# A change to a kernel

A Trainium2 kernel in raw Bass. Each change is traced through the code before it is run; then its result is given, and at the end why.

## The inputs

From the reference program:

~~~python
D_MODEL = 1024
BATCH = 1
SEQ = 128
DEPTH = 4
DEC_BATCH = 1
DEC_SEQ = 128
PAST_LEN = 128
GRID_W = 64
N_MIXERS = 3
N_DN = (DEPTH + 2) // 3
N_SC = (DEPTH + 1) // 3
N_NA = DEPTH // 3
N_DENSE = (DEPTH + 1) // 2
N_MOE = DEPTH // 2
DN_DK = 128
DN_DV = 128
DN_HEADS = D_MODEL // DN_DK
DN_CONV = 3
DN_CHUNK = 64
SC_CONV = 3
NA_HD = 64
NA_HEADS = D_MODEL // NA_HD
WIN_H = 8
WIN_W = 16
NA_QB = WIN_W
NA_KB = 2 * WIN_W
D_FF = 2816
N_EXPERTS = 8
TOP_K = 2
D_FF_EXPERT = 1408
EPS = 1e-6
NEG_INF = -1e30
kernel_name = "hybrid_diffusion_trunk_step"
~~~

The reference program's inputs, by name, type and shape:

~~~text
x_prompt: float32 [1, 128, 1024]
x_sample: float32 [1, 128, 1024]
state_dn: float32 [1, 2, 2, 8, 128, 128]
cache_na_k: float32 [1, 1, 16, 128, 64]
cache_na_v: float32 [1, 1, 16, 128, 64]
c: float32 [1, 1024]
c_ctx: float32 [1024]
ada_w: float32 [4, 1024, 6144]
ada_b: float32 [4, 6144]
norm_mix: float32 [4, 1024]
norm_ffn: float32 [4, 1024]
dn_w_in: float32 [2, 1024, 4096]
dn_w_ab: float32 [2, 1024, 32]
dn_conv: float32 [2, 3, 3072]
dn_a_log: float32 [2, 2, 8]
dn_dt_bias: float32 [2, 2, 8]
dn_norm: float32 [2, 128]
dn_w_out: float32 [2, 1024, 1024]
sc_w_in: float32 [1, 1024, 3072]
sc_conv: float32 [1, 3, 1024]
sc_w_out: float32 [1, 1024, 1024]
na_w_qkv: float32 [1, 1024, 3072]
na_q_norm: float32 [1, 64]
na_k_norm: float32 [1, 64]
na_rpb: float32 [1, 16, 15, 31]
na_w_out: float32 [1, 1024, 1024]
ff_w_gu: float32 [2, 1024, 5632]
ff_w_down: float32 [2, 2816, 1024]
moe_router: float32 [2, 1024, 8]
moe_w_gu: float32 [2, 8, 1024, 2816]
moe_w_down: float32 [2, 8, 1408, 1024]
~~~

## The kernel

This version passes the check below. Parts that the changes do not touch are left out, as marked.

~~~python
from contextlib import ExitStack
import numpy as np
import concourse.bass as bass
from concourse import mybir
ALU = mybir.AluOpType
ACT = mybir.ActivationFunctionType
AX = mybir.AxisListType
F32 = mybir.dt.float32
P = 128
DM = 1024
KC = DM // P
T = 128
NT = 2 * T
DEPTH = 4
H = 8
# ... lines 16 to 34 left out
KIND = ["dn", "sc", "na", "dn"]
C_ID, C_ONE, C_TF, C_TB, C_BLK, C_NAM, C_IDC, C_LEV = 0, 128, 256, 384, 512, 640, 768, 832
# ... lines 37 to 60 left out
            x = C_LEV + (2 * l + d) * HB
            c[:, x:x + HB] = m[1 - d if l == 0 else d]
    c[:, C_RK:C_RK + NE * NE] = (np.arange(NE)[:, None] > np.arange(NE)[None, :]).reshape(-1)
    return c
N_IN = {"dn": 16, "sc": 12, "na": 12}
ADA_K, ADA_T = KC, 3
ADA_N = ADA_K * ADA_T
EARLY, GATES, CORE, NA_IN, NA_GATES = 8, 16, 48, 8, 16
def sequence(l):
# ... lines 70 to 76 stand in the diff
        for i, u in enumerate(units):
            mixed.append(u)
            if 1 <= i <= NA_IN:
                mixed.append(late[i - 1])
        units = mixed + late[NA_IN:]
    return units + [("out", i) for i in range(4)]
class Plan:
    def __init__(self):
        self.first, self.slot, self.before, self.arrived = [], [], [], []
        self.scratch, self.scratch_before, self.moe_slot, self.moe_before = {}, {}, {}, {}
        self.ada = {}
        holder, landed, ptr, held, k = [None] * SLOTS, [0] * SLOTS, 0, [], 0
        def add(n, dmas):
            nonlocal ptr
            for _ in range(n):
# ... lines 92 to 99 left out
        for l in range(DEPTH):
            f = {"in": {}, "out": {}}
            if KIND[l] != "sc":
# ... lines 103 to 106 left out
                self.scratch_before[l] = ("moe" if any(k == "moe" for k, _ in kinds) else
                                          max([m for _, m in kinds], default=None))
# ... lines 109 to 125 left out
PLAN = Plan()
DN_LAYERS = [l for l in range(DEPTH) if KIND[l] == "dn"]
def trunk(nc, a, outs):
    y_p, y_s, new_dn, new_k, new_v = outs
    with ExitStack() as ctx:
        def sb(name, shape):
            return ctx.enter_context(nc.sbuf_tensor(name, shape, F32))
        def sem(name):
            return ctx.enter_context(nc.semaphore(name))
        ring = sb("ring", [P, SLOTS, SLOT])
        xT = sb("xT", [P, KC, NT])
        hT = sb("hT", [P, KC, NT])
# ... lines 138 to 145 left out
        wab = sb("wab", [P, KC, 32])
        rout = sb("rout", [P, KC, NE])
        arow = sb("arow", [P, 32])
        sm = sb("sm", [P, 24, 32])
        ps = ctx.enter_context(nc.psum_tensor("ps", [P, 8, 512], F32))
        y_rows = nc.dram_tensor("y_rows", (RND * P, DM), F32, kind="Internal").ap()
        rpad = nc.dram_tensor("rpb_rows", (NH * 3, GRID_W * 127), F32, kind="Internal").ap()
        ident = cst[:, C_ID:C_ID + P]
        ones = cst[:, C_ONE:C_ONE + P]
        tri = [cst[:, C_TF:C_TF + P], cst[:, C_TB:C_TB + P]]
# ... lines 156 to 178 left out
        mixT = wk(0, KC, NT)
# ... lines 180 to 209 left out
        qT, kT, zT = wk(W1, KC, NT), wk(W2, KC, NT), wk(W3, KC, NT)
        vtok = wk(W4, H, 2, P)
        ktok = hT[:, 0:4, :].rearrange("p a b -> p (a b)").rearrange("p (h n) -> p h n", h=H)
# ... lines 213 to 215 left out
        slot_in = [sem(f"slot_in{i}") for i in range(SLOTS)]
        consts_in, x_in, par_in, c_in = sem("consts_in"), sem("x_in"), sem("par_in"), sem("c_in")
        small_in = sem("small_in")
        s0_in, ctx_in, rpb_in, rpb_rows, bias_in = (sem("s0_in"), sem("ctx_in"), sem("rpb_in"),
                                                    sem("rpb_rows"), sem("bias_in"))
        state_out = [sem("state_out0"), sem("state_out1")]
        kv_out, y_out = sem("kv_out"), sem("y_out")
        unit_done = sem("unit_done")
        p_pro, p_ss, p_gu, p_ab, p_at = (sem("p_" + n) for n in ("pro", "ss", "gu", "ab", "at"))
        d_ae, d_ar = sem("d_ae"), sem("d_ar")
        p_l2, p_vt, p_kt, p_ct, p_fin = (sem("p_" + n) for n in ("l2", "vt", "kt", "ct", "fin"))
        p_kk, p_w, p_ut, p_y, p_z, p_tz, p_o = (
            sem("p_" + n) for n in ("kk", "w", "ut", "y", "z", "tz", "o"))
        p_s, p_pt, p_av = sem("p_s"), sem("p_pt"), sem("p_av")
# ... lines 230 to 235 stand in the diff
        a_chain, a_pro, a_sq, a_rs, a_h, a_pj, a_sl, a_silu, a_l2sq, a_l2n, a_l2r, a_gate = (
            sem("a_" + n) for n in ("chain", "pro", "sq", "rs", "h", "pj", "sl", "silu", "l2sq", "l2n", "l2r", "gate"))
        a_dec, a_qe, a_ut, a_y, a_z, a_o = (sem("a_" + n) for n in ("dec", "qe", "ut", "y", "z", "o"))
        a_cp, a_exp, a_pt, a_mix = (sem("a_" + n) for n in ("cp", "exp", "pt", "mix"))
        o_z, filled = sem("o_z"), sem("filled")
        moe_in = [sem(f"moe_in{x}") for x in range(SLOTS)]
        moe = {n: sem(f"m_{n}") for n in
             ("p_gu", "p_tr", "p_dn", "p_ga", "p_ht", "p_rt", "p_yt", "p_gd", "p_td",
              "a_silu", "a_at", "a_y", "a_xg", "a_ht", "a_lg", "a_lo", "a_sd", "a_td",
              "d_act", "d_y", "d_g", "d_xg", "d_ht", "d_sel", "d_np", "d_lg", "d_idx", "d_yt", "d_ad", "y_out", "o_all", "o_but",
# ... lines 246 to 252 stand in the diff
        MIX0 = {0: 0, 1: 4, 3: 8}
        SMALL = {0: 48, 1: 64, 3: 112}
        FFN0 = {0: 0, 2: 22}
        FB = [0, 1, 7]
        GU_FREE = {0: 1, 1: 2, 4: 3, 5: 4, 2: 5, 3: 6, 6: 5, 7: 6}
        DN_FREE = {8: 2, 9: 3, 10: 4}
        GATE, UP, GATE_D, UP_D = [0, 4, 6], [1, 5, 7], 2, 3
        PG, PU = [0, 2, 0], [1, 3, 1]
# ... lines 261 to 265 left out
        def spread(pairs, x, n):
            at = n * pairs + x
            return (at + 1) * CORE // (n * H // 2) > at * CORE // (n * H // 2)
        def ps4(b):
            return ps[:, b, :].rearrange("p (c n) -> p c n", c=4)
        def sv(i, *dims):
            n = int(np.prod(dims))
            v = sm[:, i, 0:n]
            if len(dims) == 1:
                return v
            names = "abcd"[:len(dims)]
            return v.rearrange("p (%s) -> p %s" % (" ".join(names), " ".join(names)),
                               **dict(zip(names, dims)))
        DTB, EXPA, U_, BCP, MAX0, AU, EX, LN1, EB, G_, B1, BETA, GC, TG, EG, KD, NEG_EG, BKD = range(18)
# ... lines 280 to 291 left out
        def ROWS512(l, core=False):
            if KIND[l] == "na":
                return scratch(l, 4096, 512)
            return hT[:, 4:6, :].rearrange("p k n -> p (k n)") if core else scratch(l, 4608, 512)
        def CB(l, b): return scratch(l, 520 * b, 2, 2, 130)
        def CY(l, b): return scratch(l, 1040 + 512 * b, 2, NT)
        def SQ(l, b): return scratch(l, (7168 if KIND[l] == "na" else 2560) + 512 * b, 512)
        def RS(l, b): return scratch(l, (8192 if KIND[l] == "na" else 3584) + 512 * b, 512)
# ... lines 300 to 303 left out
        def pair(t, w):
            return t[:, 2 * w:2 * w + 2, :].rearrange("p c n -> p (c n)")
        block = ctx.enter_context(nc.Block())
        @block.sync
        def _(sp):
# ... lines 309 to 316 left out
            def free(kind, m):
# ... lines 318 to 322 left out
                elif kind == "unit":
                    sp.wait_ge(unit_done, m + 1)
# ... lines 325 to 348 left out
            for l in range(DEPTH):
# ... lines 350 to 388 left out
                if l % 2 == 0:
# ... lines 390 to 392 left out
                    with sp.Fori(1, DFF // DFE) as it:
                        for j in range(SLOTS):
                            sp.wait_ge(unit_done, it * SLOTS + (n0 + j - SLOTS + 1))
# ... lines 396 to 419 left out
        def _(po):
# ... lines 421 to 435 left out
            def dn_small(j):
                po.dma_start(wab[:], a["dn_w_ab"][j].rearrange("(k p) n -> p k n", p=P)).then_inc(small_in, 16)
                po.dma_start(arow[0:1, 0:16], a["dn_a_log"][j:j + 1].rearrange("o d h -> o (d h)")) \
                    .then_inc(small_in, 16)
                po.dma_start(arow[0:1, 16:32], a["dn_dt_bias"][j:j + 1].rearrange("o d h -> o (d h)")) \
                    .then_inc(small_in, 16)
            def dn_states(l):
                i, j = DN_LAYERS.index(l), l // 3
                if isinstance(PLAN.scratch_before[l], int):
                    po.wait_ge(unit_done, PLAN.scratch_before[l] + 1)
# ... lines 446 to 448 left out
                for h in range(H):
                    po.wait_ge(a_o, H * i + h + 1)
# ... lines 451 to 484 left out
            po.dma_start(rpad.rearrange("r (c u) -> r c u", u=127),
                         rpb_sb[0:48, None, :].to_broadcast([48, GRID_W, 127])).then_inc(rpb_rows, 16)
            dn_states(0)
            po.dma_start(rout[:], a["moe_router"][0].rearrange("(k p) n -> p k n", p=P)).then_inc(small_in, 16)
# ... lines 489 to 501 left out
            po.wait_ge(d_vt, VT0[2] + 2)
# ... lines 503 to 510 left out
            po.dma_start(rout[:], a["moe_router"][1].rearrange("(k p) n -> p k n", p=P)).then_inc(small_in, 16)
            experts(3)
            for out in state_out:
                po.wait_ge(out, 8 * H * len(DN_LAYERS))
        @block.tensor
        def _(pe):
            def mm(out, lhsT, rhs, start=True, stop=True, **kw):
                return pe.matmul(out, lhsT, rhs, start=start, stop=stop, **kw)
# ... lines 519 to 522 left out
            for b in range(4):
                for k in range(2):
                    for g in range(2):
                        c = 2 * b + k
                        ins = pe.transpose(ps[:, 2 + b, (2 * k + g) * P:(2 * k + g + 1) * P],
                                           xtok[:, g, c * P:(c + 1) * P], ident)
                ins.then_inc(p_pro, 1)
            pe.wait_ge(c_in, 32)
            pe.transpose(ps[:, 1, 0:16], prow[0:16, 8, :], ident[0:16, 0:16]).then_inc(p_pro, 1)
            ada_next, ada_turned = [0], [0]
            def ada_turn(tr, buf):
                t = ada_turned[0]
                ada_turned[0] += 1
                pe.wait_ge(d_ae, t + 1)
                for c in range(4):
                    ins = pe.transpose(ps[:, tr, c * P:(c + 1) * P], buf[:, c * P:(c + 1) * P], ident)
                ins.then_inc(p_at, 1)
            def ada(acc, tr, buf):
                i = ada_next[0]
                ada_next[0] += 1
                n, k = PLAN.ada[i], i % ADA_K
                if k == 0 and ada_turned[0] < i // ADA_K:
                    ada_turn(tr, buf)
                arrive(n)
                for q in range(4):
                    ins = mm(ps[32 * q:32 * q + 2, acc, :], csil[:, :, k],
                             ring[:, PLAN.slot[n], 512 * q:512 * q + 512], k == 0, k == ADA_K - 1)
                ins.then_inc(unit_done, 1)
            def norm(s):
                for k in range(KC):
                    if k % 2 == 0:
                        pe.wait_ge(a_sq, 4 * s + k // 2 + 1)
                    ins = mm(ps[:, 7, 0:NT], ones, hT[:, k, :], k == 0, k == KC - 1)
# ... lines 556 to 562 stand in the diff
                    for k in range(KC):
                        if s is not None and c == 0:
                            pe.wait_ge(d_h, 8 * s + k + 1)
# ... lines 566 to 571 stand in the diff
                for i in range(4):
                    if i >= 2:
                        pe.wait_ge(d_x, 8 * l + i - 1)
                    project(PLAN.first[l]["out"][i], i % 2, mixT)
            def sums(l, w, src_bank, mat):
                pe.wait_ge(a_l2sq, L20[l] + w + 1)
                if w >= 2:
                    pe.wait_ge(a_l2n, L20[l] + w - 1)
                mm(ps[:, src_bank, :], mat, SQ(l, w % 2)).then_inc(p_l2, 1)
# ... lines 581 to 623 stand in the diff
                    for d in range(2):
                        for g in range(2):
                            yield 2 * d + g, d, g
                def cols(b, c):
                    return ps[:, b, c * P:(c + 1) * P]
                def s_kk(h, p, hd, X, Y, Z):
                    if hd % H < 2:
                        pe.wait_ge(d_gate, 3 * i + 3)
                    if h >= 2:
                        pe.wait_ge(a_o, hd - 1)
                    for c, d, g in combos():
                        k = (2 * d + g) * H + h
                        mm(cols(X, c), sv(G_, 32)[:, k:k + 1].to_broadcast([P, P]), tri[d])
                    for g in range(2):
                        q, kk = qT[:, h, g * P:(g + 1) * P], kT[:, h, g * P:(g + 1) * P]
                        mm(cols(Y, g), kk, kk)
                        mm(cols(Y, 2 + g), kk, q)
                    for d in range(2):
                        ins = mm(cols(Z, d), kT[:, h, P:NT], S0(l)[:, d, h, :])
# ... lines 643 to 660 left out
                    def f(h, p, hd, X, Y, Z):
                        pe.wait_ge(a_ut, nth(hd, lev - 1, LEV))
                        for c, r in blocks():
                            ins = mm(ps[r, X, HB * c:HB * c + HB], AT(l, p)[r, c, r], UT(l, p)[r, 0, c, :])
                        ins.then_inc(p_w, 1)
                    return f
                def s_ut(lev):
                    def f(h, p, hd, X, Y, Z):
                        pe.wait_ge(d_m, nth(hd, lev - 1, LEV - 1))
                        last = lev == LEV - 1
                        if not last:
                            for c, r in blocks():
                                mm(utps(Y, 0, c, r), UT(l, p)[r, 1, c, :], MW(l, p)[r, c, :], False, False,
                                   skip_group_check=True)
                        for c, r in blocks():
                            ins = mm(utps(Y, 1, c, r), MW(l, p)[r, c, :], UT(l, p)[r, 1, c, :], False, last,
                                     skip_group_check=True)
                        ins.then_inc(p_ut, 1)
# ... lines 679 to 726 left out
            def shortconv(l):
                u = PLAN.first[l]["in"]
                for n in range(12):
                    j, part = n // 3, n % 3
                    if n >= 2:
# ... lines 732 to 734 left out
                        else:
                            pe.wait_ge(a_pj, PJ0[l] + 2 * (m // 3) + m % 3 + 1)
                    project(u[n], n % 2, hT, 2 * l if n == 0 else None)
                pe.wait_ge(d_mix, MIX0[l] + 4)
            def attention(l):
                u = PLAN.first[l]["in"]
                for w in range(12):
                    if w >= 2:
                        pe.wait_ge(a_pj, PJ0[l] + w - 1)
# ... lines 744 to 753 left out
                pe.wait_ge(a_pj, PJ0[l] + 12)
                for m in range(4):
                    if m >= 2:
                        pe.wait_ge(d_vt, VT0[l] + m - 1)
# ... lines 758 to 762 left out
                pe.wait_ge(d_ar, ada_turned[0])
# ... lines 764 to 768 left out
                pe.wait_ge(d_vt, VT0[l] + 4)
                pe.wait_ge(d_l2, L20[l] + 8)
# ... lines 771 to 776 left out
                pe.wait_ge(d_ar, ada_turned[0])
# ... lines 778 to 817 left out
            def experts(l):
                s, i, q0 = 2 * l + 1, l // 2, done[0]
                mm(ps[:, 1, 0:P], ones, tri[0])
                pe.wait_ge(small_in, SMALL[l] + (16 if l == 3 else 0))
# ... lines 822 to 836 left out
                mm(ps[:, 3, 8:16], ones, sel[:, 0, :], False, True, skip_group_check=True).then_inc(moe["p_rt"], 1)
                mm(ps[:, 0, 0:8], ones, sel[:, 0, :], True, False)
                mm(ps[:, 0, 0:8], ones, sel[:, 1, :], False, True).then_inc(moe["p_rt"], 1)
# ... lines 840 to 998 left out
            def ffn(l):
# ... lines 1000 to 1015 left out
                def down(it, j, start=False, stop=False):
# ... lines 1017 to 1021 left out
                    return ins.then_inc(unit_done, 1)
# ... lines 1023 to 1056 left out
        def _(act):
            chained = [0]
            def link(ins):
                chained[0] += 1
                ins.then_inc(a_chain, 1)
                act.wait_ge(a_chain, chained[0])
            def f(out, in_, fn, **kw):
                return act.activation(out, in_, fn, **kw)
# ... lines 1065 to 1067 left out
            f(csil[:].rearrange("p g k -> p (g k)"), sv(LG, 16), ACT.Silu).then_inc(a_pro, 1)
            def norm(s):
                act.preload_act_table_set("natural_log_exp_and_others")
                for b in range(4):
# ... lines 1072 to 1075 left out
                    f(hT[:, 2 * b:2 * b + 2, :], xT[:, 2 * b:2 * b + 2, :], ACT.Square).then_inc(a_sq, 1)
# ... lines 1077 to 1080 left out
                for k in range(KC):
                    act.wait_ge(d_nx, 4 * s + k // 2 + 1)
                    f(hT[:, k, P:NT], mixT[:, k, P:NT], ACT.Identity, scale=gscs[:, l, m, k, 1:2],
                      bias=mods[:, l, 24 * m + k, 1:2]).then_inc(a_h, 1)
            def groups(l, srcs, w0, scale, ready):
                n = len(srcs)
                def square(w):
                    ready(w)
                    if w >= 2:
                        act.wait_ge(p_l2, L20[l] + w0 + w - 1)
                    f(SQ(l, (w0 + w) % 2), srcs[w], ACT.Square).then_inc(a_l2sq, 1)
                act.preload_act_table_set("natural_log_exp_and_others")
                square(0)
                for w in range(n):
                    if w + 1 < n:
                        square(w + 1)
                    v = w0 + w
                    act.wait_ge(p_l2, L20[l] + v + 1)
                    if v >= 2:
                        act.wait_ge(d_l2, L20[l] + v - 1)
                    f(RS(l, v % 2), ps[:, 2 + v % 2, :], ACT.Ln, scale=scale, bias=eps[:, 0:1]).then_inc(a_l2n, 1)
                    act.wait_ge(a_l2n, L20[l] + v + 1)
                    f(RS(l, v % 2), RS(l, v % 2), ACT.Exp, scale=-0.5).then_inc(a_l2r, 1)
            def deltanet(l):
                i = DN_LAYERS.index(l)
# ... lines 1106 to 1136 stand in the diff
                    act.wait_ge(p_kk, hd + 1)
                    act.wait_ge(d_dec, hd + 1)
                    f(flat(TT(l, p)), flat(TT(l, p)), ACT.Exp).then_inc(a_dec, 1)
                    f(QE(l, p), ps4(X)[:, 1:4:2, :], ACT.Exp).then_inc(a_qe, 1)
                def s_ut(lev):
                    def g(h, p, hd, X, Y):
                        act.wait_ge(p_ut, nth(hd, lev, LEV))
                        first = 256 if lev == LEV - 1 else 0
                        last = 256 if lev == 0 else 512
                        f(UT(l, p).rearrange("p u c n -> p (u c n)")[:, first:last], ps[:, Y, first:last],
                          ACT.Copy).then_inc(a_ut, 1)
                    return g
                def s_y(h, p, hd, X, Y):
                    act.wait_ge(p_y, hd + 1)
                    f(flat(MM(l, p)), ps[:, X, :], ACT.Copy).then_inc(a_y, 1)
                def s_z(h, p, hd, X, Y):
                    act.wait_ge(p_z, hd + 1)
                    f(TT(l, p)[HB:P, 0:2, :], ps4(Y)[HB:P, 0:2, :], ACT.Copy, scale=-1.0)
                    f(TT(l, p)[0:HB, 2:4, :], ps4(Y)[0:HB, 2:4, :], ACT.Copy, scale=-1.0).then_inc(a_z, 1)
                def s_o(h, p, hd, X, Y):
# ... lines 1157 to 1159 left out
                    f(mixT[:, h, :], ps[:, Y, 0:NT], ACT.Copy)
                    f(flat(STG(l, p)), ps[:, Y, NT:2 * NT], ACT.Copy).then_inc(a_o, 1)
                steps = [s_qe] + [s_ut(x) for x in range(LEV)] + [s_y, s_z, s_o]
                for h0 in range(0, H, 2):
                    for step in steps:
                        for p in range(2):
                            step(h0 + p, p, H * i + h0 + p, 2 + 2 * p, 3 + 2 * p)
                groups(l, [pair(mixT, m) for m in range(4)], 8, 1.0 / P,
                       lambda w: act.wait_ge(a_o, H * (i + 1)) if w == 0 else None)
            def shortconv(l):
                u = PLAN.first[l]["in"]
                for j in range(4):
                    if j >= 2:
                        act.wait_ge(d_mix, MIX0[l] + j - 1)
                    for part, t in ((0, sc_b), (1, sc_c)):
                        act.wait_ge(unit_done, u[3 * j + part] + 1)
                        f(t[:, j % 2].rearrange("p c n -> p (c n)"), ps[:, (3 * j + part) % 2, :],
                          ACT.Copy).then_inc(a_pj, 1)
            def attention(l):
                u = PLAN.first[l]["in"]
                dest = [pair(t, w) for t in (qT, kT, mixT) for w in range(4)]
                for w in range(12):
                    act.wait_ge(unit_done, u[w] + 1)
                    f(dest[w], ps[:, w % 2, :], ACT.Copy).then_inc(a_pj, 1)
                groups(l, [pair(qT, w) for w in range(4)] + [pair(kT, w) for w in range(4)], 0, 1.0 / HD,
                       lambda w: act.wait_ge(a_pj, PJ0[l] + 12) if w == 0 else None)
# ... lines 1186 to 1202 left out
                def after(j):
                    p = j % 2
                    act.wait_ge(p_pt, j + 1)
                    f(PT(p)[:, 0, :], ps[:, 4, 0:384], ACT.Copy).then_inc(a_pt, 1)
                    act.wait_ge(p_av, j + 1)
                    f(mixT[:, j, :], ps[:, 6 + p, 0:NT], ACT.Copy).then_inc(a_mix, 1)
# ... lines 1209 to 1215 left out
            def experts(l):
# ... lines 1217 to 1219 left out
                for m in range(0, 4, 2):
                    act.wait_ge(moe["p_ht"], 4 * i + m + 1)
                    f(h_tok[:, m // 2, 0:512], ps[:, 4 + m, :], ACT.Copy).then_inc(moe["a_ht"], 1)
                def tokens(q):
                    act.wait_ge(moe["p_ga"], q * 2 + (2 * i + 1))
                    f(xg[:, 0:4, :].rearrange("p k n -> p (k n)"), ps[:, 7, :], ACT.Copy).then_inc(moe["a_xg"], 1)
                def gated(q, s, first):
# ... lines 1227 to 1230 left out
                    f(mg_s[:, 0:DW], ps[:, PG[s], 0:DW], ACT.Silu).then_inc(moe["a_silu"], 1)
                def turned(q, s, first):
# ... lines 1233 to 1235 left out
                    f(ma_T[:, s, 0:2 * P + CAP], ps[:, 6, 0:2 * P + CAP], ACT.Copy).then_inc(moe["a_at"], 1)
                def output(q):
                    act.wait_ge(moe["p_dn"], q * 4 + 4)
                    act.wait_ge(moe["y_out"], q * 64 + 64)
                    f(y_w[:, 0:512], ps[:, 4, :], ACT.Copy).then_inc(moe["a_y"], 1)
# ... lines 1241 to 1266 left out
                def gated_wide(q, s):
# ... lines 1268 to 1272 left out
                    f(mg_s, ps[:, PG[s], 0:GW], ACT.Silu).then_inc(moe["a_silu"], 1)
                def turned_wide(q, s):
                    act.wait_ge(moe["p_tr"], q * 3 + (s + 1))
                    act.wait_ge(moe["p_dn"], q * 4)
                    f(ma_T[:, s, :], ps[:, 6, 0:GW], ACT.Copy).then_inc(moe["a_at"], 1)
                def wide(r):
# ... lines 1279 to 1284 left out
                    f(mg_s[:, 0:DW], ps[:, 7, 0:DW], ACT.Silu).then_inc(moe["a_sd"], 1)
# ... lines 1286 to 1289 left out
                    f(ma_Td, ps[:, 6, 0:DW], ACT.Copy).then_inc(moe["a_td"], 1)
# ... lines 1291 to 1308 left out
                for g in range(2):
                    ins = f(y_lo[:, g, :], y_lo[:, g, :], ACT.Copy, scale=w_hi_lo[:, g, 1:2])
                ins.then_inc(moe["a_lo"], 1)
            def ffn(l):
                c0 = FFN0[l]
                def unit(it, j, first):
# ... lines 1315 to 1317 left out
                    f(gate_s[:, j % 3, :], ps[:, FB[j % 3], 0:NT], ACT.Silu).then_inc(a_silu, 1)
# ... lines 1319 to 1327 left out
                (experts if l % 2 else ffn)(l)
        @block.vector
        def _(dve):
            chained = [0]
            def link(ins):
                chained[0] += 1
                ins.then_inc(d_chain, 1)
                dve.wait_ge(d_chain, chained[0])
# ... lines 1336 to 1341 stand in the diff
            dve.wait_ge(p_pro, 5)
            cp(sv(LG, 16), ps[:, 1, 0:16]).then_inc(d_pro, 1)
            def parameters():
                dve.wait_ge(p_pro, 6)
                dve.wait_ge(consts_in, 16)
                for k, r in enumerate(ROWS):
                    ins = cp(par[:, k, 0:r], ps[:, 4 + k // 4, (k % 4) * P:(k % 4) * P + r])
                link(ins)
                link(ts(sv(GQ, 2)[:, 0:1], ones[:, 0:1], float(HD) ** -0.5, None, ALU.mult))
            ada_out, ada_in = [0], [0]
            def ada_rows(acc, buf):
                t = ada_out[0]
                ada_out[0] += 1
                dve.wait_ge(unit_done, PLAN.ada[ADA_K * (t + 1) - 1] + 1)
                cp(buf, ps[:, acc, :]).then_inc(d_ae, 1)
            def modulation(tr):
                i = ada_in[0]
                ada_in[0] += 1
                l, t = i // ADA_T, i % ADA_T
                dve.wait_ge(p_at, i + 1)
                new = mods[:, l, 16 * t:16 * t + 16, :].rearrange("p (q s) g -> p s q g", q=4)
                bias = par[:, l, 16 * t:16 * t + 16].rearrange("p (q s) -> p s q", q=4)[:, :, :, None]
                got = ps[:, tr, :].rearrange("p (s q r) -> p s q r", s=4, q=4)[:, :, :, 0:2]
                tt(new, got, bias.to_broadcast([P, 4, 4, 2]), ALU.add).then_inc(d_ar, 1)
                if t != 1:
                    m = t // 2
                    dve.wait_ge(d_ar, i + 1)
                    link(stt(gscs[:, l, m], mods[:, l, 24 * m + 8:24 * m + 16, :], 1.0,
                             par[:, l, 48 + 8 * m:56 + 8 * m, None].to_broadcast([P, KC, 2]), ALU.add, ALU.mult))
            def norm(s):
                m = s % 2
                def scaled(b):
                    tt(mixT[:, 2 * b:2 * b + 2, :], xT[:, 2 * b:2 * b + 2, :],
                       rstd[:, None, :].to_broadcast([P, 2, NT]), ALU.mult).then_inc(d_nx, 1)
                dve.wait_ge(a_rs, s + 1)
                scaled(0)
                for b in range(4):
# ... lines 1379 to 1381 left out
                    for k in (2 * b, 2 * b + 1):
                        ts(hT[:, k, 0:P], mixT[:, k, 0:P], gscs[:, s // 2, m, k, 0:1], mods[:, s // 2, 24 * m + k, 0:1],
                           ALU.mult, ALU.add).then_inc(d_h, 1)
            def residual(l, b, bank, col):
                for c in range(2):
                    for g in range(2):
                        k = 2 * b + c
                        ins = stt(xT[:, k, g * P:(g + 1) * P], ps[:, bank, c * NT + g * P:c * NT + (g + 1) * P],
                                  mods[:, l, col + k, g:g + 1], xT[:, k, g * P:(g + 1) * P], ALU.mult, ALU.add)
                ins.then_inc(d_x, 1)
            def out_proj(l):
                for i in range(4):
                    dve.wait_ge(unit_done, PLAN.first[l]["out"][i] + 1)
                    residual(l, i, i % 2, 16)
            def conv(ys, xs, ws):
                def v(t):
                    return t.rearrange("p (g n) -> p g n", g=2)
                for tap, first in ((1, True), (0, False), (2, False)):
                    for c in range(2):
                        x = xs[c][:, :, tap:tap + 128]
                        if first:
                            ins = ts(v(ys[c]), x, ws[c](tap), None, ALU.mult)
                        else:
                            ins = stt(v(ys[c]), x, ws[c](tap), v(ys[c]), ALU.mult, ALU.add)
                    if tap != 2:
                        link(ins)
# ... lines 1408 to 1413 stand in the diff
                    dve.memset(CB(l, b)[:, :, :, 0:1], 0.0)
                    ins = dve.memset(CB(l, b)[:, :, :, 129:130], 0.0)
                ins.then_inc(d_conv, 1)
                for w in range(12):
                    dve.wait_ge(a_pj, PJ0[l] + w + 1)
                    if w >= 2:
                        dve.wait_ge(a_sl, SL0[l] + w - 1)
                    b = w % 2
# ... lines 1422 to 1449 stand in the diff
                for g in range(2):
# ... lines 1451 to 1462 stand in the diff
                def col(k, d, g, h):
                    n = (2 * d + g) * H + h
                    return sv(k, 32)[:, n:n + 1]
                def every(k, n, h):
                    return sv(k, 4, H)[:, 0:4:4 // n, h:h + 1].to_broadcast([P, n, P])
                cap = cst[:, C_CAP:C_CAP + 2 * P].rearrange("p (d n) -> p d n", d=2)
                def four(t):
                    return t.rearrange("p (d g) n -> p d g n", d=2)
                def s_dec(h, p, hd, X, Y, Z):
                    dve.wait_ge(p_kk, hd + 1)
                    for d in range(2):
                        for g in range(2):
                            ins = stt(TT(l, p)[:, 2 * d + g, :], ps4(X)[:, 2 * d + g, :], col(GC, d, g, h), cap[:, d, :],
                                      ALU.subtract, ALU.min)
                    ins.then_inc(d_dec, 1)
                    for d in range(2):
                        ins = stt(R0(l, p)[:, d, :], ps[:, Z, d * P:(d + 1) * P], col(NEG_EG, d, 1, h),
                                  vtok[:, h, 1, :], ALU.mult, ALU.add)
                    ins.then_inc(d_r0, 1)
                def s_qd(h, p, hd, X, Y, Z):
                    dve.wait_ge(a_dec, hd + 1)
                    for d in range(2):
                        for g in range(2):
                            c = 2 * d + g
                            ins = stt(AT(l, p)[:, c, :], ps4(Y)[:, g, :], col(BETA, d, g, h), TT(l, p)[:, c, :],
# ... lines 1488 to 1499 left out
                    def f(h, p, hd, X, Y, Z):
                        dve.wait_ge(p_w, nth(hd, lev - 1, LEV - 1))
                        tt(four(MW(l, p)), ps[:, X, 0:4 * HB].rearrange("p (d g n) -> p d g n", d=2, g=2), level(lev),
                           ALU.mult).then_inc(d_m, 1)
                    return f
                def s_v(h, p, hd, X, Y, Z):
                    dve.wait_ge(p_tz, hd + 1)
                    tt(VS(l, p), ps4(X)[:, 0:4:2, :], every(BKD, 2, h), ALU.mult)
                    tt(MM(l, p), ps4(X), every(BETA, 4, h), ALU.mult).then_inc(d_v, 1)
# ... lines 1509 to 1527 left out
                for m in range(4):
                    dve.wait_ge(a_l2r, L20[l] + 8 + m + 1)
                    t = pair(mixT, m)
                    ins = stt(t, t, par[:, 4 + l, 72:73], RS(l, m % 2), ALU.mult, ALU.mult)
                    ins.then_inc(d_l2, 1)
                    dve.wait_ge(d_l2, L20[l] + 8 + m + 1)
                    tt(t, t, pair(zT, m), ALU.mult).then_inc(d_mix, 1)
            def shortconv(l):
# ... lines 1536 to 1540 left out
                for j in range(4):
                    b = j % 2
                    dve.wait_ge(a_pj, PJ0[l] + 2 * j + 2)
                    dve.wait_ge(unit_done, u[3 * j + 2] + 1)
# ... lines 1545 to 1551 left out
                    tt(mixT[:, 2 * j:2 * j + 2, :], sc_y[:, b], sc_b[:, b], ALU.mult).then_inc(d_mix, 1)
            def attention(l):
# ... lines 1554 to 1557 left out
                for m in range(2):
                    dve.wait_ge(p_ct, m + 1)
                    cp(kctxT[:, 4 * m:4 * m + 4, :].rearrange("p c n -> p (c n)"), ps[:, 6 + m, :]).then_inc(d_ct, 1)
                for m in range(4):
                    dve.wait_ge(p_vt, VT0[l] + m + 1)
                    cp(na_vtok[:, m // 2, 512 * (m % 2):512 * (m % 2) + 512], ps[:, 4 + m % 2, :]).then_inc(d_vt, 1)
                link(ts(sv(GQ, 2)[:, 1:2], par[:, 6, 0:1], sv(GQ, 2)[:, 0:1], None, ALU.mult))
                for w in range(8):
                    t = pair(qT if w < 4 else kT, w % 4)
                    dve.wait_ge(a_l2r, L20[l] + w + 1)
                    stt(t, t, sv(GQ, 2)[:, 1:2] if w < 4 else par[:, 6, 1:2], RS(l, w % 2),
                        ALU.mult, ALU.mult).then_inc(d_l2, 1)
# ... lines 1570 to 1574 left out
                for m in range(2):
                    dve.wait_ge(p_kt, KT0[l] + m + 1)
                    cp(ktok_na[:, 512 * m:512 * m + 512], ps[:, 4 + m, :]).then_inc(d_kt, 1)
                def local(j):
# ... lines 1579 to 1588 left out
                    ts(mx, mx, -1.0, None, ALU.mult).then_inc(d_max, 1)
# ... lines 1590 to 1600 left out
                for j in range(KC):
# ... lines 1602 to 1605 left out
                    cp(PT(j % 2)[:, 1, :], ps[:, 5, 0:384]).then_inc(d_pt, 1)
            done = [0]
            def routing(l):
# ... lines 1609 to 1625 left out
                ts(sel, sel, float(TOP_K), None, ALU.is_lt).then_inc(moe["d_sel"], 1)
                dve.wait_ge(moe["d_sel"], i + 1)
                tt(e, lg, mx[:, 0:2, None].to_broadcast([P, 2, NE]), ALU.subtract).then_inc(moe["d_lg"], 1)
# ... lines 1629 to 1643 left out
                for m in range(1, 4, 2):
                    dve.wait_ge(moe["p_ht"], 4 * i + m + 1)
                    cp(h_tok[:, m // 2, 512:1024], ps[:, 4 + m, :]).then_inc(moe["d_ht"], 1)
            def overflow(l):
# ... lines 1648 to 1690 left out
                ts(rounds, mx[:, 1:2], 1.0, None, ALU.add).then_inc(moe["d_np"], 1)
# ... lines 1692 to 1700 left out
            def chosen_rows(l):
# ... lines 1702 to 1718 left out
                ts(rows_at, hi_lo, -1.0, None, ALU.add).then_inc(moe["d_idx"], 1)
            def experts(l):
# ... lines 1721 to 1729 left out
                def tokens(q):
                    dve.wait_ge(moe["p_ga"], q * 2 + (2 * i + 2))
                    cp(xg[:, 4:8, :].rearrange("p k n -> p (k n)"), ps[:, 2, :]).then_inc(moe["d_xg"], 1)
                def output(q):
                    dve.wait_ge(moe["p_dn"], q * 4 + 4)
                    dve.wait_ge(moe["y_out"], q * 64 + 64)
                    cp(y_e[:, 2, :], ps[:, 5, 0:QUARTER]).then_inc(moe["d_y"], 1)
                def output_wide(q):
                    dve.wait_ge(moe["p_dn"], q * 4 + 4)
                    dve.wait_ge(moe["y_out"], q * 64 + 64)
                    cp(y_w[:, 512:1024], ps[:, 5, :]).then_inc(moe["d_y"], 1)
# ... lines 1741 to 1798 left out
            def ffn(l):
                c0, revs = FFN0[l], DFF // DFE
                def unit(it, j, first):
                    dve.wait_ge(a_silu, it * SLOTS + (c0 + j + 1))
                    if not first or j >= 3:
                        dve.wait_ge(unit_done, it * SLOTS + (PLAN.first[l]["ffn"] + j - last_in(j) + 1))
# ... lines 1805 to 1811 left out
                dve.wait_ge(unit_done, PLAN.first[l]["ffn"] + SLOTS * revs)
# ... lines 1813 to 1824 left out
            for m in range(4):
                dve.wait_ge(p_fin, m + 1)
                cp(xtok[:, m // 2, 512 * (m % 2):512 * (m % 2) + 512], ps[:, [0, 1, 6, 7][m], :]).then_inc(d_fin, 1)
# ... lines 1828 to 1845 left out
~~~

## The check

Each version is built for the chip and then run in the instruction-level simulator with its race detector on. The run must end, and the outputs must be finite and agree with the reference within bounds. A version can fail by a data race, a semaphore race, a deadlock, NaN or inf, wrong values, a read of memory that it has not written, or a refusal by the build. The simulator fills memory that was never written with NaN and refuses most reads of bytes that still belong to an earlier tile. The race detector takes semaphore waits and drains, with what follows from them, as order. Queue order serves between TensorE's matmuls and transposes, except in the row-tile case below; on another engine it does not order a compute instruction's write after an earlier compute instruction's read, whatever the distance. It also counts as data races, when nothing orders them, two engines on one PSUM bank and 32-partition quadrant, reads included; two matmuls from different row tiles of one tiling mode into one bank and quadrant; and two Pool instructions in which different Q7 cores both read or both write the same 16 partitions, the cores being counted from each operand's start partition. A wait on an engine's compute instruction covers its earlier compute instructions. Most reads of SBUF or PSUM bytes last written under another tensor's name are refused, padding included.

## Change 1, to the kernel above

~~~diff
--- before.py
+++ after.py
@@ -70,7 +70,8 @@
     ada = [("ada", x) for x in range(ADA_N * DEPTH)]
     units = [("in", i) for i in range(N_IN[KIND[l]])]
     if l == 0:
-        units = ada[:EARLY] + units + ada[EARLY:EARLY + GATES + CORE]
+        mixed = [u for pair in zip(units, ada[EARLY:EARLY + GATES]) for u in pair]
+        units = ada[:EARLY] + mixed + ada[EARLY + GATES:EARLY + GATES + CORE]
     if KIND[l] == "na":
         late = ada[EARLY + GATES + CORE:]
         mixed = []
@@ -230,6 +231,7 @@
         d_chain, d_pro, d_x, d_h, d_prod, d_act, d_mix, d_conv, d_l2, d_vt, d_kt, d_ct = (
             sem("d_" + n) for n in ("chain", "pro", "x", "h", "prod", "act", "mix", "conv", "l2",
                                     "vt", "kt", "ct"))
+        d_z = sem("d_z")
         d_gate, d_fin, d_nx = sem("d_gate"), sem("d_fin"), sem("d_nx")
         d_dec, d_qd, d_m, d_r0, d_v = (sem("d_" + n) for n in ("dec", "qd", "m", "r0", "v"))
         d_loc, d_max, d_p, d_pt = (sem("d_" + n) for n in ("loc", "max", "p", "pt"))
@@ -246,7 +248,7 @@
               "lo_in", "hi_in0", "hi_in1")}
         ctx.enter_context(nc.allow_non_contiguous_dma("weight panels and small parameters"))
         PE_STEPS, AT_STEP = 16, [0, 1, 3, 5, 7, 9, 11, 14]
-        PJ0 = {0: 0, 1: 16, 2: 24, 3: 36}
+        PJ0 = {0: 0, 1: 12, 2: 20, 3: 32}
         SL0 = {0: 0, 3: 12}
         L20 = {0: 0, 2: 12, 3: 20}
         VT0, KT0 = {0: 0, 2: 4, 3: 8}, {0: 0, 2: 2, 3: 4}
@@ -556,7 +558,7 @@
                 ins.then_inc(p_ss, 1)
                 for _ in range(6):
                     mm(ps[:, 6, 0:2 * P], ident, cst[:, C_TF:C_TF + 2 * P])
-            def project(n, b, rhs, s=None):
+            def project(n, b, rhs, s=None, between=None):
                 arrive(n)
                 w = ring[:, PLAN.slot[n], 0:KC * 256].rearrange("p (k n) -> p k n", k=KC)
                 for c in range(2):
@@ -566,6 +568,8 @@
                             pe.wait_ge(a_h, 8 * s + k + 1)
                         ins = mm(ps[:, b, c * NT:(c + 1) * NT], w[:, k, c * P:(c + 1) * P], rhs[:, k, :],
                                  k == 0, k == KC - 1)
+                    if c == 0 and between:
+                        between()
                 ins.then_inc(unit_done, 1)
             def out_proj(l):
                 pe.wait_ge(d_ar, ada_turned[0])
@@ -581,43 +585,65 @@
             def deltanet(l):
                 i = DN_LAYERS.index(l)
                 u = PLAN.first[l]["in"]
-                for w in range(16):
-                    if w >= 2:
-                        pe.wait_ge(a_pj, PJ0[l] + w - 1)
-                    project(u[w], w % 2, hT, 2 * l if w == 0 else None)
-                pe.wait_ge(small_in, SMALL[l])
-                for g in range(2):
-                    for k in range(KC):
-                        mm(ps[:, 6, 32 * g:32 * g + 32], hT[:, k, g * P:(g + 1) * P], wab[:, k, :],
-                           k == 0, k == KC - 1)
-                mm(ps[:, 6, 64:96], ones[0:1, :], arow[0:1, :]).then_inc(p_ab, 1)
-                pe.wait_ge(a_sl, SL0[l] + 12)
-                for m in range(4):
+                def gates_in():
+                    pe.wait_ge(small_in, SMALL[l])
+                    for g in range(2):
+                        for k in range(KC):
+                            mm(ps[:, 6, 32 * g:32 * g + 32], hT[:, k, g * P:(g + 1) * P], wab[:, k, :],
+                               k == 0, k == KC - 1)
+                    mm(ps[:, 6, 64:96], ones[0:1, :], arow[0:1, :]).then_inc(p_ab, 1)
+                def v_turned(m):
+                    pe.wait_ge(a_sl, SL0[l] + 12)
                     if m >= 2:
                         pe.wait_ge(d_vt, VT0[l] + m - 1)
                     for c in range(4):
                         h, g = 2 * m + c // 2, c % 2
-                        ins = pe.transpose(ps[:, 4 + m % 2, c * P:(c + 1) * P],
-                                           mixT[:, h, g * P:(g + 1) * P], ident)
+                        ins = pe.transpose(ps[:, 4 + m % 2, c * P:(c + 1) * P], mixT[:, h, g * P:(g + 1) * P], ident)
                     ins.then_inc(p_vt, 1)
-                pe.wait_ge(a_pj, PJ0[l] + 16)
-                for w in range(8):
-                    sums(l, w, 2 + w % 2, ones)
+                def gates_sums():
+                    pe.wait_ge(d_gate, 3 * i + 2)
                     if l == 0:
-                        for _ in range(GATES // 8):
-                            ada(0, 1, ROWS512(l))
-                if l == 0:
-                    ada_turn(1, ROWS512(l))
-                pe.wait_ge(d_vt, VT0[l] + 4)
-                pe.wait_ge(d_l2, L20[l] + 8)
-                for m in range(2):
+                        pe.wait_ge(d_ar, ada_turned[0])
+                    for d in range(2):
+                        mm(ps[:, 6, 16 * d:16 * d + 16], tri[d], sv(G_, 32)[:, 16 * d:16 * d + 16])
+                    mm(ps[:, 6, 32:64], ones, sv(G_, 32)).then_inc(p_ab, 1)
+                def k_turned(m):
+                    pe.wait_ge(d_vt, VT0[l] + 4)
+                    pe.wait_ge(d_l2, L20[l] + 6 + 2 * m)
                     for c in range(4):
                         ins = pe.transpose(ps[:, 4 + m, c * P:(c + 1) * P], kT[:, 4 * m + c, 0:P], ident)
                     ins.then_inc(p_kt, 1)
-                pe.wait_ge(d_gate, 3 * i + 2)
-                for d in range(2):
-                    mm(ps[:, 7, 16 * d:16 * d + 16], tri[d], sv(G_, 32)[:, 16 * d:16 * d + 16])
-                mm(ps[:, 7, 32:64], ones, sv(G_, 32)).then_inc(p_ab, 1)
+                def l2(*ws):
+                    for w in ws:
+                        sums(l, w, 2 + w % 2, ones)
+                halves = {13: (1,), 14: (4,), 15: (7,)}
+                for w in range(16):
+                    if 2 <= w < 14:
+                        pe.wait_ge(a_pj, PJ0[l] + w - 1)
+                    elif w >= 14:
+                        pe.wait_ge(d_z, 4 * i + w - 13)
+                    project(u[w], w % 2, hT, 2 * l if w == 0 else None,
+                            (lambda w=w: l2(*halves[w])) if w in halves else None)
+                    if l == 0:
+                        ada(7, 6, ROWS512(l))
+                    if w == 1:
+                        gates_in()
+                    elif w == 12:
+                        v_turned(0)
+                        v_turned(1)
+                        l2(0)
+                    elif w == 13:
+                        v_turned(2)
+                        v_turned(3)
+                        l2(2, 3)
+                    elif w == 14:
+                        gates_sums()
+                        l2(5, 6)
+                if l == 0:
+                    ada_turn(7, ROWS512(l))
+                k_turned(0)
+                k_turned(1)
+                pe.wait_ge(d_ar, ada_turned[0])
                 pe.wait_ge(s0_in, 32 * (i + 1))
                 pe.wait_ge(d_kt, KT0[l] + 2)
                 def combos():
@@ -1106,31 +1132,33 @@
                 u = PLAN.first[l]["in"]
                 dest = [pair(t, w) for t in (qT, kT, mixT) for w in range(4)]
                 act.wait_ge(d_conv, 13 * i + 1)
-                for w in range(17):
-                    if w < 16:
+                for w in range(13):
+                    if w < 12:
                         act.wait_ge(unit_done, u[w] + 1)
-                        if w < 12:
-                            if w >= 2:
-                                act.wait_ge(d_conv, 13 * i + w)
-                            f(CB(l, w % 2).rearrange("p c g n -> p (c g) n")[:, :, 1:129], ps4(w % 2),
-                              ACT.Copy).then_inc(a_pj, 1)
-                        else:
-                            f(pair(zT, w - 12), ps[:, w % 2, :], ACT.Silu).then_inc(a_pj, 1)
+                        if w >= 2:
+                            act.wait_ge(d_conv, 13 * i + w)
+                        f(CB(l, w % 2).rearrange("p c g n -> p (c g) n")[:, :, 1:129], ps4(w % 2),
+                          ACT.Copy).then_inc(a_pj, 1)
                     if 1 <= w <= 12:
                         act.wait_ge(d_conv, 13 * i + w + 1)
                         f(dest[w - 1], CY(l, (w - 1) % 2).rearrange("p c n -> p (c n)"), ACT.Silu) \
                             .then_inc(a_sl, 1)
-                groups(l, [pair(qT, w) for w in range(4)] + [pair(kT, w) for w in range(4)], 0, 1.0,
-                       lambda w: act.wait_ge(a_sl, SL0[l] + 12) if w == 0 else None)
+                act.preload_act_table_set("natural_log_exp_and_others")
                 act.wait_ge(d_gate, 3 * i + 1)
                 f(sv(EXPA, 16), sv(DTB, 32)[:, 0:16], ACT.Exp)
                 f(sv(EB, 32), sv(BCP, 32), ACT.Exp, scale=-1.0)
                 link(f(sv(AU, 32), sv(U_, 32), ACT.Abs))
                 link(f(sv(EX, 32), sv(AU, 32), ACT.Exp, scale=-1.0))
                 f(sv(LN1, 32), sv(EX, 32), ACT.Ln, bias=ones[:, 0:1]).then_inc(a_gate, 1)
+                groups(l, [pair(qT, w) for w in range(4)] + [pair(kT, w) for w in range(4)], 0, 1.0,
+                       lambda w: act.wait_ge(a_sl, SL0[l] + 12) if w == 0 else None)
                 act.wait_ge(d_gate, 3 * i + 3)
                 f(sv(EG, 32), sv(GC, 32), ACT.Exp)
                 f(sv(KD, 32), sv(TG, 32), ACT.Exp).then_inc(a_gate, 1)
+                for m in range(4):
+                    act.wait_ge(d_z, 4 * i + m + 1)
+                    f(pair(zT, m), pair(zT, m), ACT.Silu)
+                act.preload_act_table_set("natural_log_exp_and_others")
                 def flat(t):
                     return t.rearrange("p c n -> p (c n)")
                 def s_qe(h, p, hd, X, Y):
@@ -1336,6 +1364,7 @@
             tt, ts, stt, cp = dve.tensor_tensor, dve.tensor_scalar, dve.scalar_tensor_tensor, dve.tensor_copy
             dve.memset(eps[:], EPS)
             dve.memset(ps[:, 0, :], 0.0)
+            dve.memset(ps[:, 7, :], 0.0)
             for b in range(4):
                 dve.wait_ge(p_pro, b + 1)
                 cp(pair(xT, b), ps[:, 2 + b, :]).then_inc(d_pro, 1)
@@ -1408,6 +1437,14 @@
                 return ins
             def deltanet(l):
                 i = DN_LAYERS.index(l)
+                def gates_in():
+                    dve.wait_ge(p_ab, 2 * i + 1)
+                    ab = ps[:, 6, 0:64].rearrange("p (g d k h) -> p d g k h", g=2, d=2, k=2)
+                    link(cp(sv(DTB, 32), ps[:, 6, 64:96]))
+                    dtb = sv(DTB, 32)[:, 16:32].rearrange("p (d h) -> p d h", d=2)
+                    link(tt(sv(U_, 2, 2, H), ab[:, :, :, 0, :], dtb[:, :, None, :].to_broadcast([P, 2, 2, H]), ALU.add))
+                    cp(sv(BCP, 2, 2, H), ab[:, :, :, 1, :])
+                    ts(sv(MAX0, 32), sv(U_, 32), 0.0, None, ALU.max).then_inc(d_gate, 1)
                 if isinstance(PLAN.scratch_before[l], int):
                     dve.wait_ge(unit_done, PLAN.scratch_before[l] + 1)
                 for b in range(2):
@@ -1422,28 +1459,28 @@
                     conv([CY(l, b)[:, c, :] for c in range(2)], [CB(l, b)[:, c] for c in range(2)],
                           [lambda tap, n=2 * w + c: par[:, 4 + l, 24 * tap + n:24 * tap + n + 1]
                            for c in range(2)]).then_inc(d_conv, 1)
-                dve.wait_ge(p_ab, 2 * i + 1)
-                ab = ps[:, 6, 0:64].rearrange("p (g d k h) -> p d g k h", g=2, d=2, k=2)
-                link(cp(sv(DTB, 32), ps[:, 6, 64:96]))
-                dtb = sv(DTB, 32)[:, 16:32].rearrange("p (d h) -> p d h", d=2)
-                link(tt(sv(U_, 2, 2, H), ab[:, :, :, 0, :], dtb[:, :, None, :].to_broadcast([P, 2, 2, H]), ALU.add))
-                cp(sv(BCP, 2, 2, H), ab[:, :, :, 1, :])
-                ts(sv(MAX0, 32), sv(U_, 32), 0.0, None, ALU.max).then_inc(d_gate, 1)
+                    if w == 2:
+                        gates_in()
+                    if l == 0 and w == 7:
+                        ada_rows(7, ROWS512(l))
+                    if l == 0 and w == 8:
+                        modulation(6)
                 dve.wait_ge(rpb_rows, 16)
-                for m in range(4):
+                def v_turned(m):
                     dve.wait_ge(p_vt, VT0[l] + m + 1)
                     cp(vtok[:, 2 * m:2 * m + 2].rearrange("p h g n -> p (h g n)"), ps[:, 4 + m % 2, :]).then_inc(d_vt, 1)
-                for w in range(8):
-                    t = pair(qT if w < 4 else kT, w % 4)
-                    dve.wait_ge(a_l2r, L20[l] + w + 1)
-                    stt(t, t, float(P) ** -0.5 if w < 4 else 1.0, RS(l, w % 2), ALU.mult, ALU.mult).then_inc(d_l2, 1)
-                    if l == 0:
-                        if w == 4:
-                            modulation(1)
-                        if w in (3, 7):
-                            ada_rows(0, ROWS512(l))
-                if l == 0:
-                    modulation(1)
+                def z_out(m):
+                    dve.wait_ge(unit_done, PLAN.first[l]["in"][12 + m] + 1)
+                    cp(pair(zT, m), ps[:, m % 2, :]).then_inc(d_z, 1)
+                def l2(*ws):
+                    for w in ws:
+                        t = pair(qT if w < 4 else kT, w % 4)
+                        dve.wait_ge(a_l2r, L20[l] + w + 1)
+                        stt(t, t, float(P) ** -0.5 if w < 4 else 1.0, RS(l, w % 2), ALU.mult, ALU.mult) \
+                            .then_inc(d_l2, 1)
+                z_out(0)
+                v_turned(0)
+                v_turned(1)
                 dve.wait_ge(a_gate, 2 * i + 1)
                 link(tt(sv(B1, 32), sv(MAX0, 32), sv(LN1, 32), ALU.add))
                 expa = sv(EXPA, 16).rearrange("p (d h) -> p d h", d=2)
@@ -1451,12 +1488,23 @@
                     stt(sv(G_, 2, 2, H)[:, :, g, :], sv(B1, 2, 2, H)[:, :, g, :], -1.0, expa, ALU.mult, ALU.mult)
                 link(ts(sv(EB, 32), sv(EB, 32), 1.0, None, ALU.add))
                 dve.reciprocal(sv(BETA, 32), sv(EB, 32)).then_inc(d_gate, 1)
+                l2(0, 1)
+                z_out(1)
+                v_turned(2)
+                v_turned(3)
+                l2(2, 3, 4)
+                z_out(2)
+                dve.wait_ge(p_ab, 2 * i + 2)
+                link(cp(sv(GC, 32), ps[:, 6, 0:32]))
+                tt(sv(TG, 32), ps[:, 6, 32:64], sv(GC, 32), ALU.subtract).then_inc(d_gate, 1)
+                l2(5, 6, 7)
+                z_out(3)
+                if l == 0:
+                    ada_rows(7, ROWS512(l))
+                    modulation(7)
                 for m in range(2):
                     dve.wait_ge(p_kt, KT0[l] + m + 1)
                     cp(ktok[:, 4 * m:4 * m + 4].rearrange("p h n -> p (h n)"), ps[:, 4 + m, :]).then_inc(d_kt, 1)
-                dve.wait_ge(p_ab, 2 * i + 2)
-                link(cp(sv(GC, 32), ps[:, 7, 0:32]))
-                tt(sv(TG, 32), ps[:, 7, 32:64], sv(GC, 32), ALU.subtract).then_inc(d_gate, 1)
                 dve.wait_ge(a_gate, 2 * i + 2)
                 ts(sv(NEG_EG, 32), sv(EG, 32), -1.0, None, ALU.mult)
                 link(tt(sv(BKD, 32), sv(BETA, 32), sv(KD, 32), ALU.mult))
~~~

### Trace

1. Hunks in order.
- `sequence`: layer 0 interleaves in-units with ada units 8..23.
- `d_z` added; `PJ0` becomes 0, 12, 20, 32.
- `project` gains `between`.
- PE `deltanet`: ada goes to banks 7 and 6, gate sums move from bank 7 to 6, and l2 sums and v transposes move among the projections.
- ACT: 13 trips, gate activations before `groups`, then Silu in place on `zT`.
- DVE: memset of bank 7, `gates_in` at w = 2, `ada_rows`/`modulation` inside the conv loop, `z_out`, and a new order after the loop.

2. Does the load order match what PE consumes? `zip` pairs 16 in-units with ada[8:24], giving in0, ada8, in1, ada9 up to in15, ada23. PE calls `project(u[w]...)` then `ada(7, 6, ...)` in each of 16 trips. The unit count is unchanged (8+16+16+48). `u[w]` is looked up per unit, which the interleaved attention layer already needs. The body of `Plan.add` is left out; its input has the same count, and nothing printed breaks.

3. Do the `a_pj` counts agree? Deltanet now increments 12 times (w < 12), shortconv 8, attention 12. The bases are 0, 12, 20, 32, exactly `PJ0`. Layer 3's old `+16` wait is gone.

4. Bank 7 content. Ada matmuls write only partitions 32q..32q+1, and `cp(buf, ps[:, acc, :])` reads all 128 partitions × 512. Is the rest written? `norm` fills columns 0:256, and the new memset covers 256:512. The memset precedes the DVE `d_pro` increments; the norm matmul waits `a_sq`, whose Square reads `xT` written under `d_pro`. The lines carrying that ACT wait are left out, but the passing code needs it. So no NaN and no unordered write is visible.

5. Bank 7 against ACT's read of the norm sum: `ada` for w = 0 follows `project(0)`, which waits `d_h` and `a_h` up to 8, both later than `a_rs`. Closed. The accumulation of i = 8..15 is open across trips 0..7. A `first_mm` elsewhere in the bank would clear its bits, by the Trainium skill's PSUM page; projections use banks 0/1 and gates bank 6, so none does.

6. Turn of t = 1. At w = 8, i = 16, k = 0, `ada_turned` = 1 < 2. (The early eight are turned in the prologue, as the old two `ada_rows` and two `modulation` calls imply.) PE waits `d_ae` ≥ 2. DVE gives it after conv 7, which needs `a_pj` 8 and so `project(7)`; `ada_rows` needs ada[15], issued at w = 7. No cycle. `modulation(6)` waits `p_at` 2 after conv 8, which needs only `project(8)`, earlier on PE than the turn. Closed.

7. Bank 6. `gates_in` at w = 1 writes columns 0:96; DVE reads them after conv 2. The turn at w = 8 waits for `d_ae` 2, which covers those earlier DVE reads. `gates_sums` at w = 14 waits `d_ar` 2, after the modulation read, and `d_gate` 3i+2 for `G_`. The next write in bank 6 is in the core, after `d_gate` 3i+3. Closed.

8. Banks 0/1 near the end.
- w = 12 waits `a_pj` 11 (read of w = 10), and w = 13 waits 12.
- w = 14 waits `d_z` 1 (bank 0, w = 12), and w = 15 waits `d_z` 2.
- After the loop `d_kt` + 2 is waited on, later on DVE than `z_out(3)`. Core use is covered.

9. Deadlock walk, base counts zero.
- ACT finishes `a_sl` 12 from conv 11, then needs `d_gate` 1, already given. Squares 0 and 1 give `a_l2sq` 2.
- PE at w = 12: `v_turned(0)`, `(1)`, `l2(0)`; `p_l2` 1, so `a_l2r` 1.
- In project 13, `l2(1)` gives `p_l2` 2. DVE does `z_out(0)`, v 0 and 1, `a_gate` 1, `d_gate` 2, then `l2(0,1)`.
- PE v 2 and 3 need `d_vt` 1 and 2: given. `l2(2)` needs `a_l2sq` 3 and `a_l2n` 1; `l2(3)` needs 4 and 2.
- ACT w = 2 needs `d_l2` 1: given.
- Project 14 halves: `l2(4)` needs `a_l2n` 3. DVE `l2(2,3,4)` follows `z_out(1)` and v 2, 3, all issued by PE earlier.
- `z_out(2)` needs unit 14, and `p_ab` 2 comes from `gates_sums`. PE `l2(5,6)` needs `a_l2n` 4 and 5; the latter needs `d_l2` 3: given.
- `l2(7)` in project 15 needs `a_l2n` 6, whose `d_l2` 4 is given. Last, ACT w = 7 needs `d_l2` 6, from DVE `l2(5)`.
- `z_out(3)`, `ada_rows(7)` with `d_ae` 3, the turn, `p_at` 3, then `d_kt`. It runs through.

10. Is `k_turned` early? m = 0 reads kT heads 0..3, pairs 0 and 1, which are l2 indices 4 and 5: `d_l2` ≥ 6. m = 1 waits for 8. Banks 4/5 are free after `d_vt` 4. `ktok` overlays hT, and its copy waits `p_kt`, later than every projection. `modulation(7)` reads bank 7 before `d_ar` 3, which PE waits for before core writes.

11. Who orders `zT`? DVE writes it raw and ACT waits `d_z` 4i+m+1 for in-place Silu. The DVE product at the end waits `a_l2r`, from a later ACT instruction, which covers the Silu. The value is the same as before.

12. The `rpb_rows` wait now follows deltanet's first `ada_rows` write to scratch 4608..5119. Does `rpb_sb` lie there? Its definition is left out. The wait stands directly before the `vtok` writes, and the old ACT writes to SQ and zT had none, which points to W4. Nothing printed shows overlap. CB/CY end at 2064 and RS at 4608, so the row buffer is clear of the conv buffers.

13. `small_in` 48 is now waited on at w = 1. `rout` adds its 16 only after `dn_states(0)`, which waits `a_o`, later than this wait. For layer 3 the Pool lines are partly left out; 112 is the same count. Gate slots in `sm` keep their links: `DTB` and `U_` are linked, and `EB` is changed only after `a_gate`.

14. Operands: memset and copies are fp32 on DVE, and no two-PSUM input appears. Forecast: a pass. The riskiest new access is the shared use of banks 6 and 7 by ada, closed by `d_ae` 2, `d_ar` 2 and `d_ar` 3. The remainder is the unseen placement of `rpb_sb` and the prologue.

Verdict before the run: it passes the check (chance of passing: 80 in 100).

### Result

The version passed the check. It also gave the right result on a Trainium2 chip.

## Why change 1 passed

A near version read memory that it had not written, or went out of bounds:

~~~text
RuntimeError: Attempt to read data for psum tensor ps (id: 1) accessed memory that's partially uninitialized
~~~

From that version to this one:

~~~diff
--- before.py
+++ after.py
@@ -1365,4 +1365,5 @@
             dve.memset(eps[:], EPS)
             dve.memset(ps[:, 0, :], 0.0)
+            dve.memset(ps[:, 7, :], 0.0)
             for b in range(4):
                 dve.wait_ge(p_pro, b + 1)
~~~

The weakest place is the ada accumulator's move from bank 0 to bank 7. `ada(7, 6, ROWS512(l))` writes only `ps[32 * q:32 * q + 2, acc, :]` for four q, so 8 of 128 partitions. `ada_rows` then copies `ps[:, acc, :]`, all 128 partitions and 512 columns.

Bank 0 had `dve.memset(ps[:, 0, :], 0.0)`. In bank 7 the norm sum, `ps[:, 7, 0:NT]`, writes columns 0:256 of every partition. Before the first such copy, columns 256:512 of the other 120 partitions have no printed writer except the added `dve.memset(ps[:, 7, :], 0.0)`.

The near version lacks only that line, and its message reports `psum tensor ps` as "partially uninitialized". The message names no instruction; the reader is likely the first `cp(buf, ps[:, acc, :])` on bank 7. The deciding rule comes from the check and that message: a VectorE copy may not read PSUM memory never written.

The memset does not disturb the sums. `k == 0` starts each accumulation, and the skill's PSUM page says that VectorE writes leave the `has_written` bits alone. `modulation` keeps only `[:, :, :, 0:2]` of each group of 32, so the padding is dropped from what it uses. The near version on the chip: not run.

The trace in hindsight. The forecast was right. Step 4 decided it: 8 written partitions against a 128-partition copy, norm covering 0:256 and the memset covering 256:512. The recount agrees: `PJ0` 0, 12, 20, 32; the turn at w = 8 with i = 16; `d_l2` 6 needed by ACT's last sum; scratch ends 2064 and 4608. Step 2 rested on the left-out body of `Plan.add`, step 4 partly on left-out ACT waits, step 6 on an inferred prologue, step 12 on a guess about where `rpb_sb` lies, and step 13 partly on left-out Pool lines. The pass settles these for the checker, and the chip run gave the right result. The closing step called the sharing of banks 6 and 7 riskiest; the near run points to step 4's place.

To carry over. When an accumulator whose matmuls write only a few partitions moves to another PSUM bank, and a later copy reads the whole bank, check who first writes every remaining partition and column of the new bank, including the columns that another user of the bank leaves untouched.
